# A change to a kernel

A Trainium2 kernel in Tile for eight cores. Each change is traced through the code before it is run; then its result is given, and at the end why.

## The inputs

From the reference program:

~~~python
D_MODEL = 1024
BATCH = 1
SEQ = 512
DEPTH = 1
HEAD_DIM = 64
NSA_HEADS = 8
NSA_KV_GROUPS = 2
NSA_HPG = NSA_HEADS // NSA_KV_GROUPS
RWKV_HEADS = 8
D_NSA = NSA_HEADS * HEAD_DIM
D_RWKV = RWKV_HEADS * HEAD_DIM
D_MIX = D_NSA + D_RWKV
D_KV = NSA_KV_GROUPS * HEAD_DIM
CMP_BLOCK = 32
CMP_STRIDE = 16
CMP_HIDDEN = 128
SEL_BLOCK = 64
SEL_TOPN = 16
WINDOW = 512
Q_BLOCK = 128
N_BUCKETS = 32
MAX_DISTANCE = 128
LORA_W = 64
LORA_A = 64
LORA_G = 128
D_FF = 2816
CONV_W = 3
NORM_EPS = 1e-6
GN_EPS = 64e-5
NEG_INF = -1e30
FORCE_SCORE = 1e9
NSA_SPLITS = (D_NSA, D_KV, D_KV, D_KV, D_KV, D_KV, D_KV, 3 * NSA_HEADS)
RWKV_SPLITS = (D_RWKV, D_RWKV, D_RWKV, LORA_W, LORA_A, LORA_G)
D_NSA_IN = sum(NSA_SPLITS)
D_RWKV_IN = sum(RWKV_SPLITS)
D_IN = D_NSA_IN + D_RWKV_IN
kernel_name = 'hymba_nsa_rwkv7_convffn'
_first_inputs = setup_float32
_narrow_inputs = setup_float32
~~~

The reference program's inputs, by name, type and shape, before any split over the cores:

~~~text
x: bfloat16 [1, 512, 1024]
norm1_g: bfloat16 [1, 1024]
w_in: bfloat16 [1, 1024, 3096]
q_norm_g: bfloat16 [1, 64]
k_norm_g: bfloat16 [1, 3, 64]
cmp_pos: bfloat16 [1, 2, 32, 64]
cmp_w1: bfloat16 [1, 2, 2048, 128]
cmp_b1: bfloat16 [1, 2, 128]
cmp_w2: bfloat16 [1, 2, 128, 64]
cmp_b2: bfloat16 [1, 2, 64]
rel_bias: bfloat16 [32, 8]
rwkv_mu: bfloat16 [1, 1792]
w0: bfloat16 [1, 512]
w2: bfloat16 [1, 64, 512]
a0: bfloat16 [1, 512]
a2: bfloat16 [1, 64, 512]
g2: bfloat16 [1, 128, 512]
k_k: bfloat16 [1, 512]
k_a: bfloat16 [1, 512]
r_k: bfloat16 [1, 8, 64]
ln_x_w: bfloat16 [1, 512]
ln_x_b: bfloat16 [1, 512]
w_out: bfloat16 [1, 1024, 1024]
norm2_g: bfloat16 [1, 1024]
ffn_up: bfloat16 [1, 1024, 5632]
conv_w: bfloat16 [1, 3, 5632]
conv_b: bfloat16 [1, 5632]
ffn_down: bfloat16 [1, 2816, 1024]
~~~

## The kernel

This version passes the check below. Parts that the changes do not touch are left out, as marked.

~~~python
import math
import numpy as np
from concourse import mybir, bass
BF = mybir.dt.bfloat16
F16 = mybir.dt.float16
F32 = mybir.dt.float32
ACT = mybir.ActivationFunctionType
ALU = mybir.AluOpType
AX = mybir.AxisListType
RG = [list(range(8))]
T, D, HD, FF, FC = 512, 1024, 64, 2816, 352
NB = -1e30
CDEC = -0.5 * math.exp(-0.5)
def input_shard_spec():
    return {}
def _bucket(d):
    n = np.maximum(d, 0)
    nf = np.maximum(n, 1).astype(np.float32)
    lg = 16 + (np.log(nf / np.float32(16)) / np.float32(math.log(8)) * np.float32(16)).astype(np.int32)
    return np.where(n < 16, n, np.minimum(lg, 31))
def _consts():
    p = np.arange(128)
    P_, F_ = p[:, None], p[None, :]
    ident = (P_ == F_).astype(np.float32)
    same = lambda b: (P_ // b) == (F_ // b)
# ... lines 26 to 41 left out
def kernel(tc, ins, outs):
    nc = tc.nc
    V, S, G, PE, SY = nc.vector, nc.scalar, nc.gpsimd, nc.tensor, nc.sync
# ... lines 45 to 49 left out
    bvd = nc.dram_tensor("bias_scratch", [2, 1024], BF)
# ... lines 51 to 54 left out
    def dup(a):
        return a.unsqueeze(1).broadcast_to([1, 2, 64])
    def I(n):
        return ins[n][0]
    from contextlib import ExitStack
    with ExitStack() as ctx:
        pool = ctx.enter_context(tc.sbuf_pool(name="sb", bufs=1))
        def keep(shape, dt, name, tag=None):
            return pool.tile(list(shape), dt, name=name, tag=tag or name)
        ctx1 = ExitStack()
        pool1 = ctx1.enter_context(tc.sbuf_pool(name="sb1", bufs=1))
        cur = [pool1]
        def tile(shape, dt, name, tag=None, bufs=1):
            return cur[0].tile(list(shape), dt, name=name, tag=tag or name, bufs=bufs)
# ... lines 69 to 75 left out
        RA = 8
        R_GQ, R_GK, R_KC, R_B1, R_POS, R_G2 = 18, 19, 20, 21, 23, 55
        rowA = tile([10, 128], BF, "rowA")
        CW = cat.shape[1]
        cb = keep([128, CW], BF, "cb")
        SY.dma_start(out=cb[:], in_=cat_d[:])
        rowB = tile([45, 128], BF, "rowB")
        rowC = tile([8, FC], BF, "rowC")
        NA = 18
# ... lines 85 to 87 left out
        S.dma_start(out=rowG[:], in_=I('norm1_g').rearrange("(r c) -> r c", c=128))
        S.dma_start(out=rowA[R_MUX - RA:R_MUX + 2 - RA, :], in_=I('rwkv_mu')[1536:1792].rearrange("(r c) -> r c", c=128))
        mu3 = ins['rwkv_mu'][:, 0:1536].rearrange("o (q c) -> (o q) c", q=3)
        G.dma_start(out=rowA[R_MU - RA:R_MU + 3 - RA, :], in_=mu3[:, ds(pidg * 64, 64)].unsqueeze(1).broadcast_to([3, 2, 64]))
# ... lines 92 to 94 left out
        RB = 1304
        wr = tile([128, 3, 8, 64], BF, "wr")
        wx = tile([128, 8, 256], BF, "wx")
        SY.dma_start(out=wx[:, :, 0:128], in_=win[:, :, RB + 1536:RB + 1664])
        SY.dma_start(out=wr[:, 1], in_=win[:, :, ds(pid * 64 + (RB + 512), 64)])
        SY.dma_start(out=rowA[R_H + 3 - RA:R_H + 4 - RA, :], in_=dup(ins['k_a'][:, ds(pid * 64, 64)]))
        SY.dma_start(out=rowA[R_H + 4 - RA:R_H + 5 - RA, :], in_=dup(I('r_k')[ds(pid, 1), :]))
        rbt = tile([32, 1], BF, "rbt")
        SY.dma_start(out=rbt[:], in_=ins['rel_bias'][:, ds(pid, 1)])
        ohb = tile([32, 1024], BF, "ohb")
        SY.dma_start(out=ohb[:], in_=oh_d[:])
# ... lines 106 to 109 left out
        SY.dma_start(out=w2t, in_=I('w2')[:, ds(pid * 64, 64)])
        SY.dma_start(out=a2t, in_=I('a2')[:, ds(pid * 64, 64)])
        wn = tile([128, 8, 328], BF, "wn")
        SY.dma_start(out=wn[:, :, 0:64], in_=win[:, :, ds(pid * 64, 64)])
        for q in range(4):
            SY.dma_start(out=wn[:, :, 64 + q * 64:128 + q * 64], in_=win[:, :, ds(grp * 64 + (768 + q * 128), 64)])
        SY.dma_start(out=wn[:, :, 320:323], in_=win[:, :, ds(pid * 3 + 1280, 3)])
        SY.dma_start(out=wr[:, 0], in_=win[:, :, ds(pid * 64 + RB, 64)])
        SY.dma_start(out=wr[:, 2], in_=win[:, :, ds(pid * 64 + (RB + 1024), 64)])
        bq = R_GQ - NA
        SY.dma_start(out=rowB[bq:bq + 1, :], in_=dup(ins['q_norm_g'][:, :]))
        SY.dma_start(out=rowB[bq + 1:bq + 2, :], in_=I('k_norm_g')[1:3, :].flatten().unsqueeze(0))
        SY.dma_start(out=rowB[bq + 2:bq + 3, :], in_=dup(I('k_norm_g')[0:1, :]))
        SY.dma_start(out=rowB[R_B1 - NA:R_B1 - NA + 2, :], in_=I('cmp_b1'))
        SY.dma_start(out=rowB[R_POS - NA:R_POS - NA + 32, :], in_=I('cmp_pos').rearrange("j (m r) d -> (j m) (r d)", r=2))
        SY.dma_start(out=rowB[R_G2 - NA:R_G2 - NA + 8, :], in_=I('norm2_g').rearrange("(r c) -> r c", c=128))
# ... lines 126 to 132 left out
        SY.dma_start(out=cw2[:], in_=I('cmp_w2').rearrange("j h d -> h j d"))
        cb2 = tile([1, 2, 64], BF, "cb2")
        SY.dma_start(out=cb2[:], in_=ins['cmp_b2'][:, :, :])
        SY.dma_start(out=wx[:, :, 128:256], in_=win[:, :, RB + 1664:RB + 1792])
        SY.dma_start(out=g2t, in_=I('g2')[:, ds(pid * 64, 64)])
        idf = keep([128, 128], F32, "idf")
        sl = lambda k, w=128: slice(k * 128, k * 128 + w)
        identb, identh, identf = cb[:, sl(0)], ch[:], idf[:]
# ... lines 141 to 146 left out
        ones = keep([128, 128], BF, "ones"); V.memset(ones[:], 1.0)
        onesf = keep([128, 128], F32, "onesf"); V.memset(onesf[:], 1.0)
        mhalf = keep([128, 16], F32, "mhalf"); V.memset(mhalf[:], -0.5)
        def pw(out, in_, n):
            return G.tensor_tensor(out, in_, mhalf[0:out.shape[0], 0:n], op=ALU.pow)
        with tc.psum_pool(name="ps1", bufs=1) as pp:
            def ps(tag, shape, dt=F32, bufs=None, name=None):
                return pp.tile(list(shape), dt, name=name or tag, tag=tag, bufs=bufs)
# ... lines 155 to 161 left out
            bv = tile([1, 2, 1024], BF, "bv")
# ... lines 163 to 209 left out
            def projh(idx, al):
                p = al([128, 257])
                for k in range(8):
                    for h in range(2):
                        PE.matmul(p[h * 64:h * 64 + 64, :], lhsT=wr[:, idx, k, :], rhs=hT[:, k, h * 256:h * 256 + 257],
                                  start=(k == 0), stop=(k == 7), skip_group_check=True)
                return p
            def mixh(p, idx, out):
                tmp = tile([128, 256], F32, "mixt%d" % idx, "mixt", 2)
                S.activation(tmp[:], p[:, 1:257], ACT.Copy, scale=omm[:, idx:idx + 1])
                V.scalar_tensor_tensor(out, p[:, 0:256], col(R_MU + idx), tmp[:], ALU.mult, ALU.add)
# ... lines 221 to 223 left out
            def loramm(u):
                p = t_([128, 512])
                for k in range(8):
                    PE.matmul(p[:], lhsT=wx[:, k, u * 128:u * 128 + 128], rhs=hT[:, k, 1:513], start=(k == 0), stop=(k == 7))
                return p
            def loramix(u, p):
                tmp = tile([128, 512], F32, "lmix%d" % u)
                S.activation(tmp[:], p[:], ACT.Copy, scale=omm[:, 3 + u:4 + u])
                V.scalar_tensor_tensor(tmp[:, 1:512], p[:, 0:511], col(R_MUX + u), tmp[:, 1:512], ALU.mult, ALU.add)
                return tmp
# ... lines 234 to 294 left out
            BT = tile([128, 256], BF, "BT")
            V.tensor_tensor(BT[:], En[:], kka[:], op=ALU.mult)
            AR = tile([128, 2, 2, 128], BF, "AR")
# ... lines 298 to 304 left out
            KT = tile([128, 256], BF, "KT")
            V.tensor_tensor(KT[:], En[:], k2[:], op=ALU.mult)
            nat = tile([128, 4, 323], F32, "nat")
# ... lines 308 to 341 left out
            hw = lambda h: slice(h * 256, h * 256 + 256)
            def amat(l, r, outs_, al=None):
                for h in range(2):
                    p = (al or g_)([128, 2, 128])
                    for j in range(2):
                        PE.matmul(p[:, j], lhsT=l(h, j), rhs=r(h, j), start=True, stop=True, skip_group_check=True)
                    for dst, m in outs_:
                        V.tensor_tensor(t4(dst)[:, 2 * h:2 * h + 2], p[:], bc2(m), op=ALU.mult)
# ... lines 350 to 356 left out
            IDT = tile([128, 512], F16, "IDT")
# ... lines 358 to 372 left out
            X = tile([128, 4, 128], BF, "X")
# ... lines 374 to 386 left out
            ArbT = tile([128, 4, 128], BF, "ArbT")
            AakT = tile([128, 4, 128], BF, "AakT")
            ArkT = tile([128, 4, 128], BF, "ArkT")
            def mmh(o, h, lt, r, add=None):
                for j in range(2):
                    s_ = sl(2 * h + j)
                    m_ = PE.matmul(o[:, j], lhsT=lt[:, s_], rhs=r[:, s_], start=True, stop=add is None, skip_group_check=True)
                    if add is not None:
                        m_ = PE.matmul(o[:, j], lhsT=identh, rhs=add[:, s_], start=False, stop=True, skip_group_check=True)
                return m_
# ... lines 397 to 442 left out
            WU = tile([128, 4, 128], BF, "WU")
# ... lines 444 to 468 left out
            DP = tile([128, 4, 64], F32, "DP")
# ... lines 470 to 472 left out
            NB_ = tile([128, 2, 2, 2, 64], BF, "NBK")
# ... lines 474 to 483 left out
            vb = tile([128, 4, 2, 64], F16, "vb")
# ... lines 485 to 496 left out
            for w, (dst, sc) in enumerate(((qT, gq[:]), (kT, col(R_GK)))):
                pt = nn_([128, 512], F16)
                with tc.issue_after(d4mm.ins):
                    for i in range(4):
                        PE.transpose(pt[:, sl(i)], qkn[:, i, 2 * w:2 * w + 2].rearrange("p b c -> p (b c)"), identh)
                S.activation(dst[:], pt[:], ACT.Copy, scale=sc)
            nmx = tile([128, 4, 3], F32, "nmx")
            sm = tile([128, 4, 3], F32, "sm")
            wgt = tile([128, 4, 3], F32, "wgt")
            rowm = tile([128, 1], F32, "rowm")
            with tc.issue_after(scn.ins):
                V.tensor_reduce(rowm[:], cb[:, 0:31], axis=AX.X, op=ALU.add)
                V.tensor_scalar(rowm[:], rowm[:], -1.0, 1.0, ALU.mult, ALU.add)
            V.tensor_tensor(gat[:, 0, 0:1], gat[:, 0, 0:1], rowm[:], op=ALU.mult)
            dw = tile([128, 4, 3, 128], F16, "dw")
            Pc = tile([128, 4, 31], F16, "Pc")
            Ps = {}
            pS = {}
            def sc_mm(i, b):
                L = (i + 1) * 128
                p = pS[(i, b)] = nn_([128, 512])
                PE.matmul(p[:, 0:L], lhsT=qT[hs(b), sl(i)], rhs=kT[hs(b), 0:L], start=True, stop=False, skip_group_check=True)
                PE.matmul(p[:, 0:L], lhsT=flipb, rhs=strip[:, 512 - L:512], start=False, stop=True, skip_group_check=True)
                V.tensor_reduce(nmx[:, i, b:b + 1], p[:, 0:L], axis=AX.X, op=ALU.max, negate=True)
            def sc_exp(i, b):
                L = (i + 1) * 128
                if b == 0:
                    Ps[i] = tile([128, 2, L], F16, "P%d" % i)
                S.activation(Ps[i][:, b], pS[(i, b)][:, 0:L], ACT.Exp, bias=nmx[:, i, b:b + 1], accum_out=sm[:, i, 1 + b:2 + b])
            def sc_w(i):
                V.reciprocal(wgt[:, i, 1:3], sm[:, i, 1:3])
                V.tensor_tensor(wgt[:, i, 1:3], wgt[:, i, 1:3], gat[:, i, 1:3], op=ALU.mult)
                for b in range(2):
                    if b == 0:
                        V.tensor_scalar(dw[:, i, 1 + b], identh, wgt[:, i, 1 + b:2 + b], None, ALU.mult)
                    else:
                        S.activation(dw[:, i, 1 + b], identh, ACT.Copy, scale=wgt[:, i, 1 + b:2 + b])
            PTs = {}
            def pv1(i, b):
                L = (i + 1) * 128
                pt = (g_ if i < 2 else nn_)([128, 512])
                for j in range(i + 1):
                    PE.matmul(pt[:, sl(j)], lhsT=Ps[i][:, b, sl(j)], rhs=dw[:, i, 1 + b], start=True, stop=True, skip_group_check=True)
                PTs[(i, b)] = PT = tile([128, L], F16, "PT%d%d" % (i, b))
                (S.copy if b == 0 else V.tensor_copy)(PT[:], pt[:, 0:L])
            def pv2(i, b):
                for j in range(i + 1):
                    PE.matmul(pos_[i // 2][:, sl(i % 2)], lhsT=vb[:, j, b], rhs=PTs[(i, b)][:, sl(j)], start=False, stop=False, skip_group_check=True)
            for b in range(2):
                sc_mm(0, b)
                sc_exp(0, b)
            sc_w(0)
            MT = tile([128, 4, 64], BF, "MT")
            Nn = tile([128, 8, 64], F32, "Nn")
            for r in range(2):
                pm = g_([128, 2, 64])
                for i in range(4):
                    h = i // 2
                    PE.matmul(pm[hs(h), i % 2], lhsT=WU[hs(r), i, 0:64], rhs=nb(0, i)[hs(r)], start=True, stop=True, skip_group_check=True)
                V.tensor_tensor(MT[:, r::2], pm[:], DP[:, r::2], op=ALU.add)
                pn = g_([128, 4, 64])
                for i in range(4):
                    c = 2 * i + r
                    if c == 7:
                        continue
                    hn = (c + 1) // 4
                    PE.matmul(pn[hs(hn), i], lhsT=nb(1, i)[hs(r)], rhs=vn(i)[hs(r)], start=True, stop=False, skip_group_check=True)
                    PE.matmul(pn[hs(hn), i], lhsT=nb(0, i)[hs(r)], rhs=WU[hs(r), i, 64:128], start=False, stop=True, skip_group_check=True)
                for hn in range(2):
# ... lines 566 to 571 left out
            QT = tile([128, 2, 128], BF, "QT")
            V.tensor_tensor(QT[:], pq[:].rearrange("p (j t) -> p j t", j=2), AR[:, :, 1], op=ALU.add)
            mixT = keep([128, 512], F16, "mixT")
            St = tile([128, 8, 64], BF, "St")
# ... lines 576 to 609 left out
            gn = tile([128, 4, 64], F32, "gn")
# ... lines 611 to 613 left out
            oblk = tile([128, 2], F32, "oblk")
            with tc.issue_after(scn.ins):
                V.tensor_copy(oblk[:], blk1[:, 0:128:64])
            pb = pgb[:, 256:260].rearrange("p (j h) -> p j h", j=2)
            for j in range(2):
                PE.matmul(pb[:, j], lhsT=rkb[:, sl(j)], rhs=oblk[:], start=True, stop=True, skip_group_check=True)
            bon = tile([128, 4], F32, "bon")
            V.tensor_copy(bon[:].rearrange("p (h j) -> p j h", h=2), pb)
            Ln = tile([128, 4, 64], F32, "Ln")
            Cn = tile([128, 4, 64], F32, "Cn")
            G.tensor_tensor(Ln[:], gn[:], lnb[:, 0:1].broadcast_to([128, 4, 64]), op=ALU.mult)
            for i in range(4):
                V.scalar_tensor_tensor(Cn[:, i], vn(i), bon[:, i:i + 1], lnb[:, 1], ALU.mult, ALU.add)
            mv = tile([128, 4, 2], F32, "mv")
            st6 = tile([128, 4, 6], F32, "st6")
            rs4 = tile([128, 4], F32, "rs4")
            nmr = tile([128, 4], F32, "nmr")
            yn = tile([128, 4, 64], F32, "yn")
            yo = tile([128, 4, 64], F16, "yo")
            pY = {}
            def yA(h):
                py = pY[h] = g_([128, 2, 64])
                for j in range(2):
                    i = 2 * h + j
                    PE.matmul(py[:, j], lhsT=ArkT[:, i], rhs=vn(i), start=True, stop=False, skip_group_check=True)
                    PE.matmul(py[:, j], lhsT=ArbT[:, i], rhs=WU[:, i, 64:128], start=False, stop=False, skip_group_check=True)
                    for r in range(2):
                        c = 2 * i + r
                        if c > 0:
                            PE.matmul(py[hs(r), j], lhsT=QT[hs(h), j, r * 64:r * 64 + 64], rhs=St[hs(h), c], start=False, stop=True, skip_group_check=True)
                    V.bn_stats(st6[:, i], py[:, j])
                    V.bn_aggr(mv[:, i], st6[:, i])
                V.tensor_scalar(rs4[:, i2(h)], mv[:, i2(h), 1], 64e-5, None, ALU.add)
                pw(rs4[:, i2(h)], rs4[:, i2(h)], 2)
            def yB(h):
                py = pY[h]
                V.scalar_tensor_tensor(nmr[:, i2(h)], mv[:, i2(h), 0], -1.0, rs4[:, i2(h)], ALU.mult, ALU.mult)
                for j in range(2):
                    i = 2 * h + j
                    S.activation(yn[:, i], py[:, j], ACT.Identity, scale=rs4[:, i:i + 1], bias=nmr[:, i:i + 1])
                V.tensor_tensor(yn[:, i2(h)], yn[:, i2(h)], Ln[:, i2(h)], op=ALU.mult)
                V.tensor_tensor(yo[:, i2(h)], yn[:, i2(h)], Cn[:, i2(h)], op=ALU.add)
            def yC(h):
                pt = g_([128, 256], F16)
                for j in range(2):
                    PE.transpose(pt[64:128, sl(j)], yo[:, 2 * h + j], identh)
                S.copy(mixT[64:128, hw(h)], pt[64:128, :])
            kcn = tile([31, 64], F16, "kcn")
            vcn = tile([31, 64], F16, "vcn")
            kc32 = tile([31, 64], F32, "kc32")
            ssc = tile([31, 1], F32, "ssc")
            kcT = tile([64, 31], F16, "kcT")
            PcT = tile([31, 512], F16, "PcT", "F1")
            cc_ = {}
            def kcA():
                pck = cc_['k'] = t_([31, 2, 64])
                for j in range(2):
                    PE.matmul(pck[:, j], lhsT=hg[:, j], rhs=cw2[:, j], start=True, stop=False, skip_group_check=True)
                    PE.matmul(pck[:, j], lhsT=ones[0:1, 0:31], rhs=cb2[:, j], start=False, stop=True, skip_group_check=True)
                S.activation(kc32[:], pck[:, 0], ACT.Square, accum_out=ssc[:])
                G.tensor_scalar(ssc[:], ssc[:], 1.0 / 64, 1e-6, ALU.mult, ALU.add)
                pw(ssc[:], ssc[:], 1)
                S.copy(vcn[:], pck[:, 1])
            def kcB():
                S.activation(kcn[:], cc_['k'][:, 0], ACT.Copy, scale=ssc[:])
                pt = t_([64, 31], F16)
                PE.transpose(pt[:], kcn[:], ch[0:31, 0:31])
                S.activation(kcT[:], pt[:], ACT.Copy, scale=col(R_KC, 0, 64))
            def cmpA():
                pcs = cc_['s'] = t_([128, 4, 31])
                for i in range(4):
                    PE.matmul(pcs[:, i], lhsT=qT[0:64, sl(i)], rhs=kcT[:], start=True, stop=False, skip_group_check=True)
                    PE.matmul(pcs[:, i], lhsT=bct[:, sl(i)], rhs=flip31, start=False, stop=True, skip_group_check=True)
                V.tensor_reduce(nmx[:, :, 2], pcs[:], axis=AX.X, op=ALU.max, negate=True)
            def cmpB():
                for i in range(4):
                    S.activation(Pc[:, i], cc_['s'][:, i], ACT.Exp, bias=nmx[:, i, 2:3], accum_out=sm[:, i, 0:1])
            def cmpC():
                V.reciprocal(wgt[:, :, 0], sm[:, :, 0])
                V.tensor_tensor(wgt[:, :, 0], wgt[:, :, 0], gat[:, :, 0], op=ALU.mult)
                V.tensor_tensor(Pc[:], Pc[:], wgt[:, :, 0:1].broadcast_to([128, 4, 31]), op=ALU.mult)
            def cmpD():
                pt = t_([31, 512], F16)
                for i in range(4):
                    PE.transpose(pt[:, sl(i)], Pc[:, i], identh)
                V.tensor_copy(PcT[:], pt[:])
            mr = keep([128, 2, 8, 32], F16, "mr")
            pos_ = {}
            def nsa_zero(h):
                pos_[h] = po = o_([64, 256])
                PE.matmul(po[:], lhsT=wsrc[:, 0:64], rhs=wsrc[:, 0:256], start=True, stop=False, skip_group_check=True)
            def nsa_end(h):
                PE.matmul(pos_[h][:], lhsT=vcn[:], rhs=PcT[:, hw(h)], start=False, stop=True, skip_group_check=True)
                S.copy(mixT[0:64, hw(h)], pos_[h][:])
            def a2a_mix(h):
                with tc.collective(replica_groups=RG, shared_outs=[mr[:, h]], sems=1) as cc:
                    (sem,) = cc.sems
                    n = cc.remote_dma_broadcast_einops(mr[:, h], mixT[:, hw(h)].rearrange("p (s f) -> p s f", s=8), remote_sem=sem, rearrange="R p S f -> S p R f")
                    cc.wait_inc(sem, n, acquire=[mr[:, h]])
            wdx = []
            for j, (n, ta, tb) in ((1, (128, "a1", "a3")), (2, (96, "a0", "a2"))):
                for q, tg in ((0, ta), (1, tb)):
                    w = keep([128, 4, D], BF, "wd%d%d" % (j, q), tg)
                    SY.dma_start(out=w[0:n], in_=fd[j * 128:j * 128 + n, 4 * q:4 * q + 4])
                    wdx.append(w)
            wd = lambda j, r, c: wd0[:, r, c] if j == 0 else wdx[2 * (j - 1) + r // 4][0:(128 if j == 1 else 96), r % 4, c]
            hr = [tile([128, 8, 8, 32], F16, "hr%d" % h, ("wx", "bv")[h]) for h in range(2)]
            h2 = [tile([128, 8, 32], F16, "h2%d" % h) for h in range(2)]
            act = tile([128, 3, 512], BF, "act", "wr")
            ar = tile([128, 2, 3, 8, 32], BF, "ar", "nat")
            x1 = tile([128, 2, 8, 32], F32, "x1", "ohb")
            x1g = tile([128, 2, 8, 32], F32, "x1g", "lmix0")
            sq1 = tile([128, 2, 8, 32], BF, "sq1", "D2")
            r2 = tile([32, 2], F32, "r2")
            dg = tile([32, 2, 32], F32, "dg")
            cv5 = keep([128, 3, 4, 2], F32, "cv5")
            dq = lambda q: slice(4 * q, 4 * q + 4)
            p1s, p2s, pdn = {}, {}, {}
            def woutA(h):
                p1 = p1s[h] = [g_([128, 4, 32]) for q in range(2)]
                p2s[h] = g_([128, 128])
                for q in range(2):
                    PE.matmul(p1[q][:], lhsT=wsrc[:, 0:128], rhs=wsrc[:, 0:128].rearrange("p (d f) -> p d f", d=4), start=True, stop=False, skip_group_check=True)
                for d in range(8):
                    PE.matmul(p1[d // 4][:, d % 4], lhsT=xo[:, sl(d)], rhs=cb[0:64, h * 32:h * 32 + 32], start=False, stop=False, skip_group_check=True)
            def woutB(h, q):
                p1 = p1s[h]
                for e in range(4):
                    for r in range(8):
                        PE.matmul(p1[q][:, e], lhsT=wo[:, r, sl(4 * q + e)], rhs=mr[:, h, r], start=False, stop=(r == 7), skip_group_check=True)
                S.activation(sq1[:, h, dq(q)], p1[q][:], ACT.Square)
                S.copy(x1[:, h, dq(q)], p1[q][:])
                V.tensor_tensor(x1g[:, h, dq(q)], p1[q][:], vec[:, R_G2 + 4 * q:R_G2 + 4 * q + 4].unsqueeze(2).broadcast_to([128, 4, 32]), op=ALU.mult)
            def woutC(h):
                p2 = p2s[h]
                for d in range(8):
                    PE.matmul(p2[0:32, 0:1], lhsT=sq1[:, h, d], rhs=ones[:, 0:1], start=(d == 0), stop=(d == 7), skip_group_check=True)
                V.tensor_scalar(r2[:, h:h + 1], p2[0:32, 0:1], 1.0 / D, 1e-6, ALU.mult, ALU.add)
                pw(r2[:, h:h + 1], r2[:, h:h + 1], 1)
                V.tensor_scalar(dg[:, h], identf[0:32, 0:32], r2[:, h:h + 1], None, ALU.mult)
            def norm2(h):
                p2 = p2s[h]
                PE.matmul(p2[:, 64:96], lhsT=onesf[0:32, :], rhs=dg[:, h], start=True, stop=True, skip_group_check=True)
                V.tensor_tensor(h2[h][:], x1g[:, h], p2[:, 64:96].unsqueeze(1).broadcast_to([128, 8, 32]), op=ALU.mult)
                with tc.collective(replica_groups=RG, shared_outs=[hr[h][:]], sems=1) as cc:
                    (sem,) = cc.sems
                    n = cc.remote_dma_broadcast_einops(hr[h][:].rearrange("p r d f -> p r (d f)"), h2[h][:].rearrange("p d f -> p (d f)"), remote_sem=sem, repeat="R p f -> S p R f")
                    cc.wait_inc(sem, n, acquire=[hr[h][:]])
            q32 = lambda q: slice(q * 32, q * 32 + 32)
            def resid(h):
                pdn[h] = t_([128, 256])
                for d in range(8):
                    PE.matmul(pdn[h][q32(d // 2), sl(d % 2)], lhsT=x1[:, h, d], rhs=identf, start=(d % 2 == 0), stop=False, skip_group_check=True)
            nj = lambda j: 128 if j < 2 else 96
            pus, ths = {}, {}
            fx = tile([128, 3, 2, 2], F32, "fx")
            c_ = lambda j, tap, hf: cv5[0:nj(j), j, tap, hf:hf + 1]
            def up(h, j, hf):
                n_ = nj(j)
                pu = pus[(h, j, hf)] = nn_([128, 256])
                for k in range(8):
                    PE.matmul(pu[0:n_].rearrange("p (r f) -> p r f", r=8), lhsT=wu[:, k, hf, j * 128:j * 128 + n_], rhs=hr[h][:, :, k, :], start=(k == 0), stop=(k == 7))
                u = tile([128, 256], F32, "u%d" % hf, bufs=2)
                ub = tile([128, 256], BF, "ub", bufs=2) if hf == 0 else u
                S.activation(u[0:n_], pu[0:n_], ACT.Identity, scale=c_(j, 2, hf), bias=c_(j, 3, hf))
                V.scalar_tensor_tensor(u[0:n_, 1:256], pu[0:n_, 0:255], c_(j, 1, hf), u[0:n_, 1:256], ALU.mult, ALU.add)
                V.scalar_tensor_tensor(ub[0:n_, 2:256], pu[0:n_, 0:254], c_(j, 0, hf), u[0:n_, 2:256], ALU.mult, ALU.add)
                if h == 1:
                    V.tensor_tensor(ub[0:n_, 0:2], u[0:n_, 0:2], fx[0:n_, j, hf], op=ALU.add)
                else:
                    if hf == 0:
                        S.copy(ub[0:n_, 0:2], u[0:n_, 0:2])
                    V.tensor_scalar(fx[0:n_, j, hf], pu[0:n_, 254:256], c_(j, 0, hf), None, ALU.mult)
                    V.scalar_tensor_tensor(fx[0:n_, j, hf, 0:1], pu[0:n_, 255:256], c_(j, 1, hf), fx[0:n_, j, hf, 0:1], ALU.mult, ALU.add)
                if hf == 1:
                    th = ths[(h, j)] = tile([128, 256], BF, "th", bufs=3)
                    S.activation(th[0:n_], u[0:n_], ACT.Silu)
                    return
                V.tensor_tensor(act[0:n_, j, hw(h)], ths[(h, j)][0:n_], ub[0:n_], op=ALU.mult)
            def a2a_act(h, j):
                n_ = nj(j)
                with tc.collective(replica_groups=RG, shared_outs=[ar[0:n_, h, j]], sems=1) as cc:
                    (sem,) = cc.sems
                    n = cc.remote_dma_broadcast_einops(ar[0:n_, h, j], act[0:n_, j, hw(h)].rearrange("p (s f) -> p s f", s=8), remote_sem=sem, rearrange="R p S f -> S p R f")
                    cc.wait_inc(sem, n, acquire=[ar[0:n_, h, j]])
            fin = [tile([128, 256], BF, "fin%d" % h) for h in range(2)]
            fr = [tile([128, 8, 256], BF, "fr%d" % h, ("junk", "wn")[h]) for h in range(2)]
            ov = outs[0][0].rearrange("(h r t) (q c) -> h q t r c", h=2, t=32, q=4)
            def down(h, j):
                for r in range(8):
                    for q in range(4):
                        PE.matmul(pdn[h][q32(q), :], lhsT=ar[0:nj(j), h, j, r], rhs=wd(j, r, hw(q)),
                                  start=False, stop=(j == 2 and r == 7), skip_group_check=True)
            def finish(h):
                S.copy(fin[h][:], pdn[h][:])
                with tc.collective(replica_groups=RG, shared_outs=[fr[h][:]], sems=1) as cc:
                    (sem,) = cc.sems
                    n = cc.remote_dma_broadcast_einops(fr[h][:], fin[h][:], remote_sem=sem, repeat="R p f -> S p R f")
                    cc.wait_inc(sem, n, acquire=[fr[h][:]])
                for q in range(4):
                    (SY if q % 2 == 0 else S).dma_start(out=ov[h, q], in_=fr[h][q32(q)])
            ET = mybir.EngineType
            with tc.manual_schedule(engines={ET.PE, ET.Activation, ET.DVE, ET.Pool}):
                kcA()
                G.tensor_tensor(Cn[:, 0:2], Cn[:, 0:2], gn[:, 0:2], op=ALU.mult)
                sc_mm(1, 0)
                sc_mm(1, 1)
                sc_exp(1, 0)
                yA(0)
                sc_exp(1, 1)
                kcB()
                pv1(0, 0)
                pv1(0, 1)
                cmpA()
                sc_w(1)
                cmpB()
                sc_mm(2, 0)
                cmpC()
                sc_mm(2, 1)
                yB(0)
                sc_exp(2, 0)
                pv1(1, 0)
                pv1(1, 1)
                cmpD()
                sc_exp(2, 1)
                yC(0)
                nsa_zero(0)
                pv2(0, 0)
                pv2(0, 1)
                pv2(1, 0)
                pv2(1, 1)
                nsa_end(0)
                a2a_mix(0)
                sc_mm(3, 0)
                sc_w(2)
                sc_mm(3, 1)
                sc_exp(3, 0)
                yA(1)
                pv = nn_([128, 3, 8], BF)
                for j in range(3):
                    n_ = 128 if j < 2 else 96
                    PE.transpose(pv[0:n_, j], rowC[:, j * 128:j * 128 + n_], cb[0:8, 0:8])
                for j0, j1, n_ in ((0, 2, 128), (2, 3, 96)):
                    V.tensor_copy(cv5[0:n_, j0:j1], pv[0:n_, j0:j1].rearrange("p j (a h) -> p j a h", h=2))
                sc_exp(3, 1)
                pv1(2, 0)
                pv1(2, 1)
                G.tensor_tensor(Cn[:, 2:4], Cn[:, 2:4], gn[:, 2:4], op=ALU.mult)
                sc_w(3)
                yB(1)
                nsa_zero(1)
                pv2(2, 0)
                pv2(2, 1)
                yC(1)
                woutA(0)
                woutB(0, 0)
                pv1(3, 0)
                woutB(0, 1)
                pv1(3, 1)
                woutC(0)
                pv2(3, 0)
                pv2(3, 1)
                nsa_end(1)
                norm2(0)
                a2a_mix(1)
                S.activation(act[0:1, 2, 0:8], ones[0:1, 0:8], ACT.Silu)
                woutA(1)
            with tc.manual_schedule(engines={ET.PE, ET.Pool}):
                up(0, 0, 1)
                woutB(1, 0)
                woutB(1, 1)
                woutC(1)
                up(0, 0, 0)
                up(0, 1, 1)
                norm2(1)
                up(0, 2, 1)
                up(0, 1, 0)
                up(0, 2, 0)
                resid(0)
                resid(1)
                for j in range(3):
                    a2a_act(0, j)
                for j, hf in ((0, 1), (0, 0), (1, 1), (2, 1), (1, 0), (2, 0)):
                    up(1, j, hf)
                    if hf == 0:
                        a2a_act(1, j)
                for j in range(3):
                    down(0, j)
                finish(0)
                for j in range(3):
                    down(1, j)
                finish(1)
        ctx1.close()
~~~

## The check

Each version is built for the chip and then run in the instruction-level simulator with its race detector on. The run must end, and the outputs must be finite and agree with the reference within bounds. A version can fail by a data race, a semaphore race, a deadlock, NaN or inf, wrong values, a read of memory that it has not written, or a refusal by the build. The simulator fills memory that was never written with NaN and refuses most reads of bytes that still belong to an earlier tile. Tile gives a tile its slot at its first write; tiles of one tag take their slots in the order in which the code first writes them, while other ready work may be reordered; a deadlock over slots is found when the kernel is built. The race detector takes semaphore waits and drains, with what follows from them, as order. Queue order serves between TensorE's matmuls and transposes, except in the row-tile case below; on another engine it does not order a compute instruction's write after an earlier compute instruction's read, whatever the distance. It also counts as data races, when nothing orders them, two engines on one PSUM bank and 32-partition quadrant, reads included; two matmuls from different row tiles of one tiling mode into one bank and quadrant; and two Pool instructions in which different Q7 cores both read or both write the same 16 partitions, the cores being counted from each operand's start partition. A wait on an engine's compute instruction covers its earlier compute instructions. Most reads of SBUF or PSUM bytes last written under another tensor's name are refused, padding included.

## Change 1, to the kernel above

~~~diff
--- before.py
+++ after.py
@@ -511,6 +511,7 @@
             dw = tile([128, 4, 3, 128], F16, "dw")
             Pc = tile([128, 4, 31], F16, "Pc")
             Ps = {}
+            pos_ = {}
             pS = {}
             def sc_mm(i, b):
                 L = (i + 1) * 128
@@ -541,7 +542,7 @@
                 (S.copy if b == 0 else V.tensor_copy)(PT[:], pt[:, 0:L])
             def pv2(i, b):
                 for j in range(i + 1):
-                    PE.matmul(pos_[i // 2][:, sl(i % 2)], lhsT=vb[:, j, b], rhs=PTs[(i, b)][:, sl(j)], start=False, stop=False, skip_group_check=True)
+                    PE.matmul(pos_[0][:, sl(i)], lhsT=vb[:, j, b], rhs=PTs[(i, b)][:, sl(j)], start=False, stop=False, skip_group_check=True)
             for b in range(2):
                 sc_mm(0, b)
                 sc_exp(0, b)
@@ -631,39 +632,41 @@
             yn = tile([128, 4, 64], F32, "yn")
             yo = tile([128, 4, 64], F16, "yo")
             pY = {}
-            def yA(h):
-                py = pY[h] = g_([128, 2, 64])
-                for j in range(2):
-                    i = 2 * h + j
-                    PE.matmul(py[:, j], lhsT=ArkT[:, i], rhs=vn(i), start=True, stop=False, skip_group_check=True)
-                    PE.matmul(py[:, j], lhsT=ArbT[:, i], rhs=WU[:, i, 64:128], start=False, stop=False, skip_group_check=True)
+            def yA():
+                py = pY[0] = g_([128, 4, 64])
+                for i in range(4):
+                    h, j = i // 2, i % 2
+                    PE.matmul(py[:, i], lhsT=ArkT[:, i], rhs=vn(i), start=True, stop=False, skip_group_check=True)
+                    PE.matmul(py[:, i], lhsT=ArbT[:, i], rhs=WU[:, i, 64:128], start=False, stop=False, skip_group_check=True)
                     for r in range(2):
                         c = 2 * i + r
                         if c > 0:
-                            PE.matmul(py[hs(r), j], lhsT=QT[hs(h), j, r * 64:r * 64 + 64], rhs=St[hs(h), c], start=False, stop=True, skip_group_check=True)
-                    V.bn_stats(st6[:, i], py[:, j])
+                            PE.matmul(py[hs(r), i], lhsT=QT[hs(h), j, r * 64:r * 64 + 64], rhs=St[hs(h), c], start=False, stop=True, skip_group_check=True)
+                for i in range(4):
+                    V.bn_stats(st6[:, i], py[:, i])
+                for i in range(4):
                     V.bn_aggr(mv[:, i], st6[:, i])
-                V.tensor_scalar(rs4[:, i2(h)], mv[:, i2(h), 1], 64e-5, None, ALU.add)
-                pw(rs4[:, i2(h)], rs4[:, i2(h)], 2)
-            def yB(h):
-                py = pY[h]
-                V.scalar_tensor_tensor(nmr[:, i2(h)], mv[:, i2(h), 0], -1.0, rs4[:, i2(h)], ALU.mult, ALU.mult)
-                for j in range(2):
-                    i = 2 * h + j
-                    S.activation(yn[:, i], py[:, j], ACT.Identity, scale=rs4[:, i:i + 1], bias=nmr[:, i:i + 1])
-                V.tensor_tensor(yn[:, i2(h)], yn[:, i2(h)], Ln[:, i2(h)], op=ALU.mult)
-                V.tensor_tensor(yo[:, i2(h)], yn[:, i2(h)], Cn[:, i2(h)], op=ALU.add)
-            def yC(h):
-                pt = g_([128, 256], F16)
-                for j in range(2):
-                    PE.transpose(pt[64:128, sl(j)], yo[:, 2 * h + j], identh)
-                S.copy(mixT[64:128, hw(h)], pt[64:128, :])
+                V.tensor_scalar(rs4[:], mv[:, :, 1], 64e-5, None, ALU.add)
+                pw(rs4[:], rs4[:], 4)
+                G.tensor_tensor(Cn[:], Cn[:], gn[:], op=ALU.mult)
+            def yB():
+                V.scalar_tensor_tensor(nmr[:], mv[:, :, 0], -1.0, rs4[:], ALU.mult, ALU.mult)
+                for i in range(4):
+                    S.activation(yn[:, i], pY[0][:, i], ACT.Identity, scale=rs4[:, i:i + 1], bias=nmr[:, i:i + 1])
+            def yB2():
+                V.tensor_tensor(yn[:], yn[:], Ln[:], op=ALU.mult)
+                V.tensor_tensor(yo[:], yn[:], Cn[:], op=ALU.add)
+            def yC():
+                pt = g_([128, 512], F16)
+                for i in range(4):
+                    PE.transpose(pt[64:128, sl(i)], yo[:, i], identh)
+                S.copy(mixT[64:128, :], pt[64:128, :])
             kcn = tile([31, 64], F16, "kcn")
             vcn = tile([31, 64], F16, "vcn")
             kc32 = tile([31, 64], F32, "kc32")
             ssc = tile([31, 1], F32, "ssc")
             kcT = tile([64, 31], F16, "kcT")
-            PcT = tile([31, 512], F16, "PcT", "F1")
+            PcT = tile([31, 512], F16, "PcT")
             cc_ = {}
             def kcA():
                 pck = cc_['k'] = t_([31, 2, 64])
@@ -697,80 +700,149 @@
                 for i in range(4):
                     PE.transpose(pt[:, sl(i)], Pc[:, i], identh)
                 V.tensor_copy(PcT[:], pt[:])
-            mr = keep([128, 2, 8, 32], F16, "mr")
-            pos_ = {}
-            def nsa_zero(h):
-                pos_[h] = po = o_([64, 256])
-                PE.matmul(po[:], lhsT=wsrc[:, 0:64], rhs=wsrc[:, 0:256], start=True, stop=False, skip_group_check=True)
-            def nsa_end(h):
-                PE.matmul(pos_[h][:], lhsT=vcn[:], rhs=PcT[:, hw(h)], start=False, stop=True, skip_group_check=True)
-                S.copy(mixT[0:64, hw(h)], pos_[h][:])
-            def a2a_mix(h):
-                with tc.collective(replica_groups=RG, shared_outs=[mr[:, h]], sems=1) as cc:
-                    (sem,) = cc.sems
-                    n = cc.remote_dma_broadcast_einops(mr[:, h], mixT[:, hw(h)].rearrange("p (s f) -> p s f", s=8), remote_sem=sem, rearrange="R p S f -> S p R f")
-                    cc.wait_inc(sem, n, acquire=[mr[:, h]])
-            wdx = []
-            for j, (n, ta, tb) in ((1, (128, "a1", "a3")), (2, (96, "a0", "a2"))):
-                for q, tg in ((0, ta), (1, tb)):
-                    w = keep([128, 4, D], BF, "wd%d%d" % (j, q), tg)
-                    SY.dma_start(out=w[0:n], in_=fd[j * 128:j * 128 + n, 4 * q:4 * q + 4])
-                    wdx.append(w)
-            wd = lambda j, r, c: wd0[:, r, c] if j == 0 else wdx[2 * (j - 1) + r // 4][0:(128 if j == 1 else 96), r % 4, c]
-            hr = [tile([128, 8, 8, 32], F16, "hr%d" % h, ("wx", "bv")[h]) for h in range(2)]
-            h2 = [tile([128, 8, 32], F16, "h2%d" % h) for h in range(2)]
-            act = tile([128, 3, 512], BF, "act", "wr")
-            ar = tile([128, 2, 3, 8, 32], BF, "ar", "nat")
-            x1 = tile([128, 2, 8, 32], F32, "x1", "ohb")
-            x1g = tile([128, 2, 8, 32], F32, "x1g", "lmix0")
-            sq1 = tile([128, 2, 8, 32], BF, "sq1", "D2")
-            r2 = tile([32, 2], F32, "r2")
-            dg = tile([32, 2, 32], F32, "dg")
+            def nsa_zero():
+                po = pos_[0] = t_([64, 512])
+                PE.matmul(po[:], lhsT=wsrc[:, 0:64], rhs=wsrc[:], start=True, stop=False, skip_group_check=True)
             cv5 = keep([128, 3, 4, 2], F32, "cv5")
+            def convw():
+                pv = nn_([128, 3, 8], BF)
+                for j in range(3):
+                    n_ = 128 if j < 2 else 96
+                    PE.transpose(pv[0:n_, j], rowC[:, j * 128:j * 128 + n_], cb[0:8, 0:8])
+                for j0, j1, n_ in ((0, 2, 128), (2, 3, 96)):
+                    V.tensor_copy(cv5[0:n_, j0:j1], pv[0:n_, j0:j1].rearrange("p j (a h) -> p j a h", h=2))
+            ET = mybir.EngineType
+            with tc.manual_schedule(engines={ET.PE, ET.Activation, ET.DVE, ET.Pool}):
+                kcA()
+                sc_mm(1, 0)
+                sc_mm(1, 1)
+                sc_exp(1, 0)
+                pv1(0, 0)
+                pv1(0, 1)
+                sc_mm(2, 0)
+                sc_exp(1, 1)
+                kcB()
+                yA()
+                sc_w(1)
+                cmpA()
+                sc_exp(2, 0)
+                sc_mm(2, 1)
+                cmpB()
+                pv1(1, 0)
+                pv1(1, 1)
+                sc_exp(2, 1)
+                sc_mm(3, 0)
+                cmpC()
+                yB()
+                sc_w(2)
+                sc_mm(3, 1)
+                sc_exp(3, 0)
+                nsa_zero()
+                pv2(0, 0)
+                pv2(0, 1)
+                pv2(1, 0)
+                pv2(1, 1)
+                yB2()
+                pv1(2, 0)
+                sc_exp(3, 1)
+                pv1(2, 1)
+                cmpD()
+                sc_w(3)
+                yC()
+                pv2(2, 0)
+                pv2(2, 1)
+                pv1(3, 0)
+                pv1(3, 1)
+                PE.matmul(pos_[0][:], lhsT=vcn[:], rhs=PcT[:], start=False, stop=False, skip_group_check=True)
+                convw()
+                pv2(3, 0)
+                pv2(3, 1)
+                po = pos_[0]
+                for a, f in ((slice(0, 256), S.copy), (slice(256, 512), V.tensor_copy)):
+                    f(mixT[0:64, a], po[:, a])
+                pwm = nn_([128, 512])
+                for _ in range(5):
+                    PE.matmul(pwm[:], lhsT=ones[:], rhs=wsrc[:], start=True, stop=True, skip_group_check=True)
+        wdx = []
+        for j, (n, ta, tb) in ((1, (128, "a1", "a3")), (2, (96, "a0", "a2"))):
+            for q, tg in ((0, ta), (1, tb)):
+                w = keep([128, 4, D], BF, "wd%d%d" % (j, q), tg)
+                SY.dma_start(out=w[0:n], in_=fd[j * 128:j * 128 + n, 4 * q:4 * q + 4])
+                wdx.append(w)
+        wd = lambda j, r, c: wd0[:, r, c] if j == 0 else wdx[2 * (j - 1) + r // 4][0:(128 if j == 1 else 96), r % 4, c]
+        ctx1.close()
+        pool2 = ctx.enter_context(tc.sbuf_pool(name="sb2", bufs=1))
+        cur[0] = pool2
+        mr = keep([128, 2, 8, 32], F16, "mr")
+        with tc.collective(replica_groups=RG, shared_outs=[mr[:]], sems=2) as cc:
+            ns = [cc.remote_dma_broadcast_einops(mr[:, h], mixT[:, h * 256:h * 256 + 256].rearrange("p (s f) -> p s f", s=8), remote_sem=cc.sems[h], rearrange="R p S f -> S p R f") for h in range(2)]
+            for h in range(2):
+                cc.wait_inc(cc.sems[h], ns[h], acquire=[mr[:, h]])
+        hr = [tile([128, 8, 8, 32], F16, "hr%d" % h) for h in range(2)]
+        h2 = [tile([128, 8, 32], F16, "h2%d" % h) for h in range(2)]
+        act = tile([128, 3, 512], BF, "act")
+        ar = tile([128, 2, 3, 8, 32], BF, "ar")
+        with tc.psum_pool(name="ps2", bufs=1) as pp, tc.sbuf_pool(name="sb3", bufs=2) as p3s:
+            def ps(tag, shape, dt=F32, bufs=1):
+                return pp.tile(list(shape), dt, name=tag, tag=tag, bufs=bufs)
+            x1 = tile([128, 8, 64], F32, "x1")
+            x1g = tile([128, 8, 64], F32, "x1g")
+            sq1 = tile([128, 8, 64], BF, "sq1")
+            p1 = [ps("x1%d" % q, [128, 4, 64]) for q in range(2)]
+            p2 = ps("st", [128, 128])
             dq = lambda q: slice(4 * q, 4 * q + 4)
-            p1s, p2s, pdn = {}, {}, {}
-            def woutA(h):
-                p1 = p1s[h] = [g_([128, 4, 32]) for q in range(2)]
-                p2s[h] = g_([128, 128])
-                for q in range(2):
-                    PE.matmul(p1[q][:], lhsT=wsrc[:, 0:128], rhs=wsrc[:, 0:128].rearrange("p (d f) -> p d f", d=4), start=True, stop=False, skip_group_check=True)
-                for d in range(8):
-                    PE.matmul(p1[d // 4][:, d % 4], lhsT=xo[:, sl(d)], rhs=cb[0:64, h * 32:h * 32 + 32], start=False, stop=False, skip_group_check=True)
-            def woutB(h, q):
-                p1 = p1s[h]
+            for q in range(2):
+                PE.matmul(p1[q][:], lhsT=wsrc[:, 0:128], rhs=wsrc[:, 0:256].rearrange("p (d f) -> p d f", d=4), start=True, stop=False, skip_group_check=True)
+            for d in range(8):
+                PE.matmul(p1[d // 4][:, d % 4], lhsT=xo[:, sl(d)], rhs=cb[0:64, 0:64], start=False, stop=False, skip_group_check=True)
+            for q in range(2):
                 for e in range(4):
+                    d = 4 * q + e
                     for r in range(8):
-                        PE.matmul(p1[q][:, e], lhsT=wo[:, r, sl(4 * q + e)], rhs=mr[:, h, r], start=False, stop=(r == 7), skip_group_check=True)
-                S.activation(sq1[:, h, dq(q)], p1[q][:], ACT.Square)
-                S.copy(x1[:, h, dq(q)], p1[q][:])
-                V.tensor_tensor(x1g[:, h, dq(q)], p1[q][:], vec[:, R_G2 + 4 * q:R_G2 + 4 * q + 4].unsqueeze(2).broadcast_to([128, 4, 32]), op=ALU.mult)
-            def woutC(h):
-                p2 = p2s[h]
-                for d in range(8):
-                    PE.matmul(p2[0:32, 0:1], lhsT=sq1[:, h, d], rhs=ones[:, 0:1], start=(d == 0), stop=(d == 7), skip_group_check=True)
-                V.tensor_scalar(r2[:, h:h + 1], p2[0:32, 0:1], 1.0 / D, 1e-6, ALU.mult, ALU.add)
-                pw(r2[:, h:h + 1], r2[:, h:h + 1], 1)
-                V.tensor_scalar(dg[:, h], identf[0:32, 0:32], r2[:, h:h + 1], None, ALU.mult)
-            def norm2(h):
-                p2 = p2s[h]
-                PE.matmul(p2[:, 64:96], lhsT=onesf[0:32, :], rhs=dg[:, h], start=True, stop=True, skip_group_check=True)
-                V.tensor_tensor(h2[h][:], x1g[:, h], p2[:, 64:96].unsqueeze(1).broadcast_to([128, 8, 32]), op=ALU.mult)
-                with tc.collective(replica_groups=RG, shared_outs=[hr[h][:]], sems=1) as cc:
-                    (sem,) = cc.sems
-                    n = cc.remote_dma_broadcast_einops(hr[h][:].rearrange("p r d f -> p r (d f)"), h2[h][:].rearrange("p d f -> p (d f)"), remote_sem=sem, repeat="R p f -> S p R f")
-                    cc.wait_inc(sem, n, acquire=[hr[h][:]])
+                        PE.matmul(p1[q][:, e], lhsT=wo[:, r, sl(d)], rhs=mr[:, :, r, :], start=False, stop=(r == 7), skip_group_check=True)
+                S.activation(sq1[:, dq(q)], p1[q][:], ACT.Square)
+                for e in range(4):
+                    d = 4 * q + e
+                    mm = PE.matmul(p2[0:64, 0:1], lhsT=sq1[:, d], rhs=ones[:, 0:1], start=(d == 0), stop=(d == 7), skip_group_check=True)
+            pwm = ps("up", [128, 512], bufs=4)
+            with tc.issue_after(mm.ins):
+                for _ in range(5):
+                    PE.matmul(pwm[:], lhsT=ones[:], rhs=wo[:, 0, 0:512], start=True, stop=True, skip_group_check=True)
+            for q in range(2):
+                cx = S.copy(x1[:, dq(q)], p1[q][:])
+            with tc.issue_after(cx.ins):
+                S.activation(act[0:1, 2, 0:8], ones[0:1, 0:8], ACT.Silu)
+            r2 = tile([64, 1], F32, "r2")
+            V.tensor_scalar(r2[:], p2[0:64, 0:1], 1.0 / D, 1e-6, ALU.mult, ALU.add)
+            pw(r2[:], r2[:], 1)
+            for q in range(2):
+                V.tensor_tensor(x1g[:, dq(q)], p1[q][:], vec[:, R_G2 + 4 * q:R_G2 + 4 * q + 4].unsqueeze(2).broadcast_to([128, 4, 64]), op=ALU.mult)
+            dg = tile([64, 64], F32, "dg")
+            V.tensor_scalar(dg[:], identf[0:64, 0:64], r2[:], None, ALU.mult)
+            mm = PE.matmul(p2[:, 64:128], lhsT=onesf[0:64, :], rhs=dg[:], start=True, stop=True, skip_group_check=True)
             q32 = lambda q: slice(q * 32, q * 32 + 32)
-            def resid(h):
-                pdn[h] = t_([128, 256])
-                for d in range(8):
-                    PE.matmul(pdn[h][q32(d // 2), sl(d % 2)], lhsT=x1[:, h, d], rhs=identf, start=(d % 2 == 0), stop=False, skip_group_check=True)
+            pdn = [ps("dn", [128, 256]), ps("x10", [128, 256])]
+            with tc.issue_after(mm.ins):
+                for h in range(2):
+                    for d in range(8):
+                        mm = PE.matmul(pdn[h][q32(d // 2), sl(d % 2)], lhsT=x1[:, d, q32(h)], rhs=identf, start=(d % 2 == 0), stop=False, skip_group_check=True)
+            with tc.issue_after(mm.ins):
+                for _ in range(4):
+                    PE.matmul(pwm[:], lhsT=ones[:], rhs=wo[:, 0, 0:512], start=True, stop=True, skip_group_check=True)
+            for h in range(2):
+                V.tensor_tensor(h2[h][:], x1g[:, :, q32(h)], p2[:, 64 + 32 * h:96 + 32 * h].unsqueeze(1).broadcast_to([128, 8, 32]), op=ALU.mult)
+            with tc.collective(replica_groups=RG, shared_outs=[hr[0][:], hr[1][:]], sems=2) as cc:
+                ns = [cc.remote_dma_broadcast_einops(hr[h][:].rearrange("p r d f -> p r (d f)"), h2[h][:].rearrange("p d f -> p (d f)"), remote_sem=cc.sems[h], repeat="R p f -> S p R f") for h in range(2)]
+                for h in range(2):
+                    cc.wait_inc(cc.sems[h], ns[h], acquire=[hr[h][:]])
+            hw = lambda h: slice(h * 256, h * 256 + 256)
             nj = lambda j: 128 if j < 2 else 96
             pus, ths = {}, {}
             fx = tile([128, 3, 2, 2], F32, "fx")
             c_ = lambda j, tap, hf: cv5[0:nj(j), j, tap, hf:hf + 1]
             def up(h, j, hf):
                 n_ = nj(j)
-                pu = pus[(h, j, hf)] = nn_([128, 256])
+                pu = pus[(h, j, hf)] = ps("up", [128, 256], bufs=4)
                 for k in range(8):
                     PE.matmul(pu[0:n_].rearrange("p (r f) -> p r f", r=8), lhsT=wu[:, k, hf, j * 128:j * 128 + n_], rhs=hr[h][:, :, k, :], start=(k == 0), stop=(k == 7))
                 u = tile([128, 256], F32, "u%d" % hf, bufs=2)
@@ -813,86 +885,11 @@
                 for q in range(4):
                     (SY if q % 2 == 0 else S).dma_start(out=ov[h, q], in_=fr[h][q32(q)])
             ET = mybir.EngineType
-            with tc.manual_schedule(engines={ET.PE, ET.Activation, ET.DVE, ET.Pool}):
-                kcA()
-                G.tensor_tensor(Cn[:, 0:2], Cn[:, 0:2], gn[:, 0:2], op=ALU.mult)
-                sc_mm(1, 0)
-                sc_mm(1, 1)
-                sc_exp(1, 0)
-                yA(0)
-                sc_exp(1, 1)
-                kcB()
-                pv1(0, 0)
-                pv1(0, 1)
-                cmpA()
-                sc_w(1)
-                cmpB()
-                sc_mm(2, 0)
-                cmpC()
-                sc_mm(2, 1)
-                yB(0)
-                sc_exp(2, 0)
-                pv1(1, 0)
-                pv1(1, 1)
-                cmpD()
-                sc_exp(2, 1)
-                yC(0)
-                nsa_zero(0)
-                pv2(0, 0)
-                pv2(0, 1)
-                pv2(1, 0)
-                pv2(1, 1)
-                nsa_end(0)
-                a2a_mix(0)
-                sc_mm(3, 0)
-                sc_w(2)
-                sc_mm(3, 1)
-                sc_exp(3, 0)
-                yA(1)
-                pv = nn_([128, 3, 8], BF)
-                for j in range(3):
-                    n_ = 128 if j < 2 else 96
-                    PE.transpose(pv[0:n_, j], rowC[:, j * 128:j * 128 + n_], cb[0:8, 0:8])
-                for j0, j1, n_ in ((0, 2, 128), (2, 3, 96)):
-                    V.tensor_copy(cv5[0:n_, j0:j1], pv[0:n_, j0:j1].rearrange("p j (a h) -> p j a h", h=2))
-                sc_exp(3, 1)
-                pv1(2, 0)
-                pv1(2, 1)
-                G.tensor_tensor(Cn[:, 2:4], Cn[:, 2:4], gn[:, 2:4], op=ALU.mult)
-                sc_w(3)
-                yB(1)
-                nsa_zero(1)
-                pv2(2, 0)
-                pv2(2, 1)
-                yC(1)
-                woutA(0)
-                woutB(0, 0)
-                pv1(3, 0)
-                woutB(0, 1)
-                pv1(3, 1)
-                woutC(0)
-                pv2(3, 0)
-                pv2(3, 1)
-                nsa_end(1)
-                norm2(0)
-                a2a_mix(1)
-                S.activation(act[0:1, 2, 0:8], ones[0:1, 0:8], ACT.Silu)
-                woutA(1)
             with tc.manual_schedule(engines={ET.PE, ET.Pool}):
-                up(0, 0, 1)
-                woutB(1, 0)
-                woutB(1, 1)
-                woutC(1)
-                up(0, 0, 0)
-                up(0, 1, 1)
-                norm2(1)
-                up(0, 2, 1)
-                up(0, 1, 0)
-                up(0, 2, 0)
-                resid(0)
-                resid(1)
-                for j in range(3):
-                    a2a_act(0, j)
+                for j, hf in ((0, 1), (0, 0), (1, 1), (2, 1), (1, 0), (2, 0)):
+                    up(0, j, hf)
+                    if hf == 0:
+                        a2a_act(0, j)
                 for j, hf in ((0, 1), (0, 0), (1, 1), (2, 1), (1, 0), (2, 0)):
                     up(1, j, hf)
                     if hf == 0:
@@ -903,4 +900,3 @@
                 for j in range(3):
                     down(1, j)
                 finish(1)
-        ctx1.close()
~~~

### Trace

1. The diff, hunk by hunk.
- `pos_ = {}` moves up; `pv2` writes `pos_[0][:, sl(i)]` instead of two half tiles.
- `yA`, `yB`, `yC` lose `h`: one `py` of `[128, 4, 64]`, one `pt` of `[128, 512]`; the `Cn` multiply moves into `yA`; `yB2` is split off. `PcT` leaves tag `"F1"`.
- `nsa_zero` takes `t_([64, 512])`; `convw` is new; the first schedule is reordered and ends with five warm-up matmuls.
- `ctx1.close()` moves ahead of the output projection; pools `sb2`, `ps2` and `sb3` open. `mr` is exchanged in one collective with two semaphores.
- Projection, norm and residual run over 64 columns outside a manual schedule. `up` uses PSUM tag `"up"`, four buffers. The second schedule keeps only up, down and finish.

2. Does `po` deadlock on the tag of `t_`? The definition of `t_` is left out. The passing code's `resid(0)` and `resid(1)` hold two `t_` tiles until `finish`, so at least two can live together. New order of first writes: `pck`, the `pt` of `kcB`, `pcs`, `po`, the `pt` of `cmpD`. `pck` is last read in `kcB`, and `pcs` in `cmpB`, both issued before `nsa_zero`. `po` then holds one slot to the end, and `cmpD` gets the other. No cycle.

3. If `nn_` had only two slots A and B: (1,0) A, (1,1) B, (2,0) A after `sc_exp(1, 0)`, (2,1) B after `sc_exp(1, 1)`. Then (3,0) follows `sc_exp(2, 0)` and (3,1) follows `sc_exp(2, 1)`. `pv1(2, 0)` follows `sc_exp(3, 0)` and `pv1(2, 1)` follows `sc_exp(3, 1)`. The releasing instruction always stands earlier. For `g_`, `py` is held from `yA` to `yB`, and `pv1(1, 0)` and `pv1(1, 1)` come between; each is released by its own copy, so one further slot suffices, and the passing `yA(0)` with `pv1(0, *)` already shows two.

4. Accumulation bits in `py`: 4 × 64 × 4 = 1024 bytes, one bank. Trip i=0: `start=True` at column block 0, `ArbT` adds, r=0 is skipped as c=0, r=1 adds on partitions 64–127. Trip i=1: its `start=True` clears the bits of the bank, not the data; group 0 is already complete. The same holds at i=3, c=6 and 7. No group is reopened.

5. Row tiles in `py`. `lhsT=QT[hs(h), ...]` uses rows 0–63 for i=0,1 and rows 64–127 for i=2,3, now into one bank and the same quadrants `hs(r)`; formerly each bank saw one `h`. Is that the row-tile conflict? Between the last h=0 write (i=1, r=1) and the first h=1 write (i=2, r=0) stand `ArkT[:, 2]` and `ArbT[:, 2]`, both with contraction over 128 partitions. They use every row group, hence no row tile alongside another in the same mode, and the Trainium skill's tensor page says matmuls start and end in program order. The two half-array writes are thus separated by full-array ones to the same bank. The order rests on the queue edges half→full→half; this is the tightest place.

6. Values in `po`. The zeroing matmul has `start=True` over all 512 columns (2048 bytes, one bank). `pv2(0,0)` fills columns 0–127, `pv2(3,1)` columns 384–511; `PcT` adds over all. No matmul has `stop=True`. The PSUM page says `last_mm` has no effect, and in the passing code `py[0:64, 0]` (c=0) is read without a stop under the same `skip_group_check`. The final reads by `S.copy` and `V.tensor_copy` touch one bank from two engines; Tile orders any same-bank pair of two engines in one tensor. `wsrc[:]` must be 512 wide; its line is left out.

7. `yA` to `yC`, operands: `rs4[:]` `[128, 4]` with `mhalf[:, 0:4]`; `Cn` and `gn` are SBUF `[128, 4, 64]`, legal on Pool. Both Pool instructions start at partition 0, so cores keep their own partitions. `Cn[:]` is multiplied once, and `yB2` reads it later through Tile's waits. `yC` writes 512 f16 columns at partitions 64–127, 1024 bytes; `mixT` is then whole: rows 64–127 here, 0–63 from `po`.

8. Who still lives after `ctx1.close()`? `cb`, `ones`, `onesf`, `idf`, `mixT`, `cv5` and `mr` are `keep`. `hr`, `h2`, `act`, `ar`, `fr`, `fx` and `u` are made in `sb2` after `cur[0] = pool2`. `xo`, `wo`, `wu`, `wd0`, `vec` and `wsrc` are created on left-out lines; whether each is in `sb` is not shown. `sb2` replaces the larger `sb1`, so space shrinks overall.

9. Remote writes into `hr` and `ar` land where `sb1` lay. Can a fast peer write too early? The outputs are declared `shared_outs` of a collective, whose ready signals the peers wait for. For `mr`, each half has its own semaphore `cc.sems[h]` and its own `wait_inc`, with no shared count.

10. `ps2` banks: `x10`, `x11`, `st`, `up`×4, `dn` = 8 of 8. `pdn[1]` reuses `"x10"` with one slot: `p1[0]` is read by the Square, the `x1` copy and the `x1g` multiply, all coded before the residual, none of them needing `pdn`. `pwm` takes one of four `up` slots and ends before `up(0, 0, 1)`.

11. Projection: `rhs=mr[:, :, r, :]` is `[128, 2, 32]`, 64 elements against `p1[q][:, e]` of 64. Column h·32+f matches `cb[0:64, 0:64]` and later `x1[:, d, q32(h)]`. The shapes differ in rank but not in count; whether the builder wants equal rank is not shown.

12. Norm: `p2[0:64, 0:1]` accumulates d=0..7 in one column. The later `start=True` on columns 64–127 clears bits only; it depends on `dg`, hence on the read of column 0. `onesf[0:64]` with `dg` `[64, 64]` spreads 64 scales; `h2[h]` takes 64+32h to 96+32h. Correct.

13. Residual: d=0 starts quadrant 0, d=1 overwrites columns 128–255 on cleared bits, and d=6,7 do quadrant 3. Could d odd run ahead of d even, now that no manual schedule holds PE? Both read the same half of `x1` (d=0–3 or 4–7) and write one bank of the same tile `pdn[h]`, the even one first in code. A swap would lose data, but nothing printed makes one. `down` then accumulates without start.

14. Second schedule: `th` has three buffers and at most two live. `fx` is written at h=0, read at h=1. `a2a_act(0, j)` follows `up(0, j, 0)`, which writes that part of `act`.

15. Weighing: no certain fault was found. Open are the hidden pools of `xo`, `wo`, `wu`, `wd0`, `vec` and `wsrc` and the rank in step 11. The riskiest new access is the h=1 write into `py` after h=0 writes, closed by the full-height `lhsT=ArkT[:, i]` matmul between them. A pass is expected; if it fails, a data race in `py` is likeliest.

Verdict before the run: it passes the check (chance of passing: 70 in 100).

### Result

The version failed with a data race.

~~~text
concourse.bass_interp.WorkerRaceCondition: Worker process crashed during simulation: 1 (exit code 1), 2 (exit code 1), 3 (exit code 1), 4 (exit code 1), 5 (exit code 1), 6 (exit code 1), 7 (exit code 1), 8 (exit code 1)
Worker 1 raised bass_rust.PsumBankConflict: PSUM bank conflict (core 0): PE WRITE(g_998) and the earlier PE WRITE(g_998) both use PSUM bank 1, partitions 0-31, and nothing orders them: the earlier instruction is PE instruction #787 and engine PE is only synchronized with PE instructions through #767. PSUM collision: two Tensor Engine matmuls from different row tiles (stationary operands at SBUF partitions 0 and 64, tiling mode 64x64) write the same PSUM bank quadrant (partitions 0-63 and 0-63) without ordering. The PE array runs different row tiles of one tiling mode concurrently; on trn2 this [cut]
Prior Instruction I-1004 :  PE Matmult out=[dt.float32@g_998_set+64:[[256, 64], [1, 64]]] in=[dt.bfloat16@St_824_set+128:[[512, 64], [1, 64]], dt.bfloat16@QT_821_set+128:[[256, 64], [1, 64]]] start_tensor_calc=False stop_tensor_calc=True tile_size=(64, 64) tile_position=(0, 0) ldweights=False  layer=timed_kernel
Current Instruction I-1008 :  PE Matmult out=[dt.float32@g_998_set+128:[[256, 64], [1, 64]]] in=[dt.bfloat16@St_824_set+33024:[[512, 64], [1, 64]], dt.bfloat16@QT_821_set+16384:[[256, 64], [1, 64]]] start_tensor_calc=False stop_tensor_calc=True tile_size=(64, 64) tile_position=(64, 0) ldweights=False  layer=timed_kernel
Prior Instruction Traceback:
File "kernel.py", line 725, in kernel
yA()
File "kernel.py", line 644, in yA
PE.matmul(py[hs(r), i], lhsT=QT[hs(h), j, r * 64:r * 64 + 64], rhs=St[hs(h), c], start=False, stop=True, skip_group_check=True)
~~~

## Trying a fix

The message names two writes of g_998, which is `py`. The prior one, I-1004, writes at +64 from `St` +128: i=1, r=0, c=2, stationary rows 0-63, tile position (0, 0). The current one, I-1008, writes at +128 from `St` +33024: i=2, r=0, c=4, position (64, 0). Both are 64x64 tiles on partitions 0-63 of bank 1. Step 5 took the full-height matmuls between them as order, but the detector has PE synchronized only through #767. The message is cut after its general remark. The unsplit `py` joined the halves in one bank, and moving `V.bn_stats` into a second loop removed every read between them. With one `py`, a repair needs a wait or an explicit drain between i=1 and i=2. `V.bn_stats` back in the matmul loop gives it without another PSUM slot; two tiles would need one.

~~~diff
--- before.py
+++ after.py
@@ -643,5 +643,4 @@
                         if c > 0:
                             PE.matmul(py[hs(r), i], lhsT=QT[hs(h), j, r * 64:r * 64 + 64], rhs=St[hs(h), c], start=False, stop=True, skip_group_check=True)
-                for i in range(4):
                     V.bn_stats(st6[:, i], py[:, i])
                 for i in range(4):
~~~

The read of `py[:, 1]` waits for the i=1 matmuls, and the i=2 `ArkT` write to the same bank waits for that read, so PE is synchronized past I-1004 before I-1008. Slots, values and engine order otherwise stay, and no wait forms a cycle because each read precedes the next write in code. The remaining risk is a second fault in the new pools or the unscheduled projection that this early stop hid; a pass is likelier. Chance of passing: 79 in 100.

The patched version passed the check.

The pass confirms that reads between the halves satisfy the detector; the patched version was not run on a chip. The patch cures the fault but adds more order than needed: only the step from i=1 to i=2 needed one, yet PE now also waits from i=0 to i=1 and from i=2 to i=3. It gives up the change's separate `V.bn_stats` loop. One `py` per `h`, both live in banks of their own, would keep the row tiles apart without these waits; whether `g_` has a slot for the second is on lines left out.

## Why change 1 failed

The Trainium skill's PSUM page has the rule: different row tiles may not write one bank at the same time, and software must order them. Before the change, each `h` had its own `py = pY[h] = g_([128, 2, 64])`. The page measured error 1004 or silently wrong sums for such writes. Whether the full-height matmuls between these two would prevent the collision on a chip is not settled.

The trace in hindsight. Step 5 found the right conflict, but it paired i=1, r=1, which lands on partitions 64-127, with i=2, r=0 on partitions 0-63; the reported earlier write is i=1, r=0. It saw rightly that full-array matmuls stand between the halves, but then closed the question wrongly: "The order rests on the queue edges half→full→half". Step 15 repeats this when it calls the access "closed" by the `ArkT` matmul. The check's text says queue order serves between TensorE's matmuls and transposes, "except in the row-tile case below". In the failing version no printed line makes the PE wait between the two writes; in the patched version the `V.bn_stats` reads do. Step 1 lists the merged `py` but not that `V.bn_stats` moved into a loop of its own. Its "keeps only up, down and finish" is also wrong, since the second schedule keeps the `a2a_act` calls too. Step 5's "formerly each bank saw one `h`" says more than the printed code shows, since a later tile can reuse a bank once the earlier one is released.

Step 4's "No group is reopened" holds. Step 13 asked only about order: `x1[:, d, q32(h)]` has full height, so no row tiles arise there. Step 6 quotes `py[0:64, 0]` as read without a stop; for c=0 that is right.

Step 15 named a race in `py` as the likeliest failure, yet gave 70 for a pass.

To carry over. When a change merges PSUM tiles, list the stationary operand's start partition for each matmul into the merged bank and quadrant. Two different row tiles of one mode that write one bank and quadrant need an order from a semaphore wait or a drain, or separate banks or quadrants, and full-array matmuls issued between them did not satisfy the checker.
